# A change to a kernel

A Trainium2 kernel in Tile. Each change is traced through the code before it is run; then its result is given, and at the end why.

## The inputs

From the reference program:

~~~python
D_MODEL = 1024
BATCH = 1
SEQ = 512
DEPTH = 2
GRID_W = 64
CTX_LEN = 256
NORM_EPS = 1e-6
N_MOD = 6
POOL_WINDOWS = (2, 4, 8, 16)
POOL_GROUP = 64
POOL_WIDTH = POOL_GROUP * len(POOL_WINDOWS)
N_HEADS = 8
N_KV_HEADS = 2
HEAD_DIM = 64
Q_PER_KV = N_HEADS // N_KV_HEADS
ATTN_WIDTH = N_HEADS * HEAD_DIM
KV_WIDTH = N_KV_HEADS * HEAD_DIM
Q_BLOCK = 128
ROPE_THETA = 10000.0
HG_HEADS = 4
HG_DK = 64
HG_DV = 64
HG_WIDTH = HG_HEADS * HG_DK
HG_CHUNK = 16
D_FF = ((8 * D_MODEL + 3 * 256 - 1) // (3 * 256)) * 256
IN_SIZES = (POOL_WIDTH,
            ATTN_WIDTH, KV_WIDTH, KV_WIDTH,
            HG_WIDTH, HG_WIDTH,
            HG_WIDTH, HG_WIDTH,
            HG_WIDTH,
            D_MODEL, D_MODEL, D_MODEL)
IN_WIDTH = sum(IN_SIZES)
IN_SPLITS = tuple(int(s) for s in np.cumsum(IN_SIZES)[:-1])
kernel_name = "hybrid_pool_gqa_hgrn2_dit_trunk"
_drawn_inputs = setup_inputs
def setup_inputs(seed: int = 0) -> dict:
    key = jax.random.key(seed)
    ks = jax.random.split(key, 24)
    f32 = jnp.float32
    nrm = lambda k, shape, s: jax.random.normal(k, shape, f32) * s
    return {
        'x': nrm(ks[0], (BATCH, SEQ, D_MODEL), 1.0),
        'c': nrm(ks[1], (BATCH, D_MODEL), 1.0),
        'ctx': nrm(ks[2], (BATCH, CTX_LEN, D_MODEL), 1.0),
        'c_ctx': nrm(ks[3], (D_MODEL,), 1.0),
        'w_ada': nrm(ks[4], (DEPTH, D_MODEL, N_MOD * D_MODEL), 0.5 * D_MODEL ** -0.5),
        'b_ada': nrm(ks[5], (DEPTH, N_MOD * D_MODEL), 0.01),
        'norm1_w': 1.0 + nrm(ks[6], (DEPTH, D_MODEL), 0.02),
        'w_in': nrm(ks[7], (DEPTH, D_MODEL, IN_WIDTH), D_MODEL ** -0.5),
        'pool_w': nrm(ks[8], (DEPTH, len(POOL_WINDOWS), POOL_GROUP, POOL_GROUP), POOL_GROUP ** -0.5),
        'pool_scale': 1.0 + nrm(ks[9], (DEPTH, POOL_WIDTH), 0.1),
        'q_norm_w': 1.0 + nrm(ks[10], (DEPTH, HEAD_DIM), 0.02),
        'k_norm_w': 1.0 + nrm(ks[11], (DEPTH, HEAD_DIM), 0.02),
        'hg_lb_logits': nrm(ks[12], (DEPTH, 2, HG_WIDTH), 0.5),
        'hg_norm_w': 1.0 + nrm(ks[13], (DEPTH, HG_DV), 0.02),
        'w_branch_pool': nrm(ks[14], (DEPTH, POOL_WIDTH, D_MODEL), POOL_WIDTH ** -0.5),
        'w_branch_attn': nrm(ks[15], (DEPTH, ATTN_WIDTH, D_MODEL), ATTN_WIDTH ** -0.5),
        'w_branch_hg': nrm(ks[16], (DEPTH, HG_WIDTH, D_MODEL), HG_WIDTH ** -0.5),
        'w_out': nrm(ks[17], (DEPTH, D_MODEL, D_MODEL), D_MODEL ** -0.5),
        'norm2_w': 1.0 + nrm(ks[18], (DEPTH, D_MODEL), 0.02),
        'w_ffn_in': nrm(ks[19], (DEPTH, D_MODEL, 2 * D_FF), D_MODEL ** -0.5),
        'w_ffn_out': nrm(ks[20], (DEPTH, D_FF, D_MODEL), D_FF ** -0.5),
    }
def setup_inputs(seed=0):
    import zlib
    import numpy as np
    out = dict(_drawn_inputs(seed))
    spreads = {}
    factors = {'ctx': 5.298,
     'b_ada': 3.652,
     'norm1_w': 6.532,
     'pool_scale': 2.673,
     'q_norm_w': 8.0,
     'k_norm_w': 8.0,
     'hg_norm_w': 8.0,
     'norm2_w': 6.79}
    for name, (base, spread) in spreads.items():
        noise = np.random.default_rng([zlib.crc32(name.encode()), seed]).standard_normal(out[name].shape)
        drawn = base * np.exp(spread * noise) if base else spread * noise
        out[name] = jnp.asarray(drawn.astype(out[name].dtype))
    for name, factor in factors.items():
        out[name] = (out[name] * factor).astype(out[name].dtype)
    return out
~~~

## The kernel

This version passes the check below. Parts that the changes do not touch are left out, as marked.

~~~python
from contextlib import ExitStack
import concourse.bass as bass
import concourse.tile as tile
from concourse import mybir
from concourse._compat import with_exitstack
F32 = mybir.dt.float32
F32R = mybir.dt.float32r
I32 = mybir.dt.int32
U8 = mybir.dt.uint8
AF = mybir.ActivationFunctionType
ALU = mybir.AluOpType
AX = mybir.AxisListType
PSUM = bass.MemoryType.PSUM
P = 128
SEQ = 512
CTX = 256
TOK = SEQ + CTX
D = 1024
KD = D // P
DEPTH = 2
NH = 8
NKV = 2
HD = 64
D_FF = 2816
NF = D_FF // P
FPARTS = ((0, 8), (8, 7), (15, 7))
EPS = 1e-6
# ... lines 28 to 34 stand in the diff
    ps = a.ap[0][0]
    return bass.AP(
        tensor=a.tensor,
        offset=a.offset + p0 * ps + off,
        ap=[[ps, n]] + [list(x) for x in dims],
    )
@with_exitstack
def trunk_kernel(ctx: ExitStack, tc: tile.TileContext, io):
    nc = tc.nc
    cst = ctx.enter_context(tc.tile_pool(name="cst", bufs=1))
    pg = ctx.enter_context(tc.tile_pool(name="pg", bufs=NG))
    pw = ctx.enter_context(tc.tile_pool(name="pw", bufs=1))
    pt = ctx.enter_context(tc.tile_pool(name="pt", bufs=1))
    ps = ctx.enter_context(tc.tile_pool(name="ps", bufs=1, space=PSUM))
    dr = ctx.enter_context(tc.tile_pool(name="dr", bufs=1, space=bass.MemoryType.DRAM))
# ... lines 50 to 64 stand in the diff
        return t
    xt = []
    for i in range(KD // 2):
        t = gt(f"x0_{i}")
        nc.sync.dma_start(t, io["xT"][:, 2 * i : 2 * i + 2, :])
        xt.append(t)
    cvec = const("cvec", [P, KD, 2])
    b_ada = const("b_ada", [P, DEPTH, 48])
    normw = const("normw", [P, DEPTH, 2, KD])
    ident = const("ident", [P, P])
    lbl = const("lb", [P, DEPTH, 4])
    masks = cst.tile([P, 7, P], U8, name="masks_u8")
    mstage = pg.tile([P, 7, P], F32, tag="G", name="mstage", padded_shape=[P, 12, P])
    nc.gpsimd.dma_start(mstage, io["masks"])
# ... lines 79 to 89 stand in the diff
        x = pt.tile([P, n], F32, tag="rs_x", name="rs_x", bufs=3)
        y = pt.tile([P, n], I32, tag="rs_y", name="rs_y", bufs=3)
        t = pt.tile([P, n], F32, tag="rs_t", name="rs_t", bufs=3)
        nc.vector.tensor_scalar(x, ss, scale, EPS, ALU.mult, ALU.add)
        nc.vector.tensor_scalar(y, x.bitcast(I32), 1, None, ALU.logical_shift_right)
        nc.vector.tensor_scalar(y, y, -1.0, float(0x5F3759DF), ALU.mult, ALU.add)
        yf = y.bitcast(F32)
        for _ in range(3):
            nc.vector.scalar_tensor_tensor(t, yf, -0.5, yf, ALU.mult, ALU.mult)
# ... lines 99 to 144 stand in the diff
        sc = 8 if n == 0 else 32
        nc.vector.scalar_tensor_tensor(
            amul[l][:, n, 0:nvec, :],
            ada[l][:, 0:nvec, sc : sc + 8],
            1.0,
            normw[:, l, n, :].unsqueeze(1).to_broadcast([P, nvec, KD]),
            ALU.add,
            ALU.mult,
        )
    def xsl(x, d, a, b):
        return x[d // 2][:, d % 2, a:b]
    def norm(l, n, x, groups, h):
        for gi, (a, b) in enumerate(groups):
            w = b - a
            nt = w // P
            acc = t2("nacc", w)
            for d in range(KD):
                sq = acc if d == 0 else t2("nsq", w)
                nc.scalar.activation(sq, xsl(x, d, a, b), AF.Square)
                if d:
                    nc.vector.tensor_tensor(acc, acc, sq, ALU.add)
            tp = pm("nrm_t")
            for j in range(nt):
                nc.tensor.transpose(tp[:, j * P : (j + 1) * P], acc[:, j * P : (j + 1) * P], ident)
            ss = pt.tile([P, nt], F32, tag="nss", name="nss", bufs=2)
            nc.vector.tensor_reduce(ss, tp[:, :w].rearrange("p (j k) -> p j k", k=P), AX.X, ALU.add)
            r = rsqrt(ss, nt, 1.0 / D)
            rb = pm("nrm_b")
            for j in range(nt):
                nc.tensor.matmul(
                    rb[:, j * P : (j + 1) * P],
                    r[:, j : j + 1].to_broadcast([P, P]),
                    ident,
# ... lines 178 to 184 stand in the diff
                nc.vector.tensor_tensor(t, xsl(x, d, a, b), rb[:, :w], ALU.mult)
                nc.scalar.activation(
                    t,
                    t,
                    AF.Identity,
                    bias=ada[l][:, v, sh + d : sh + d + 1],
                    scale=amul[l][:, n, v, d : d + 1],
                )
                split(h[d][:, 0, a:b], h[d][:, 1, a:b], t)
    def split(hi, lo, src):
        nc.scalar.copy(hi, src)
        nc.vector.tensor_tensor(lo, src, hi.bitcast(F32), ALU.subtract)
    def load_w(src, kc, ncol=P):
        pad = [P, 1024 // ncol, ncol]
        hp = pad[1] // 2
        hi = pw.tile([P, kc, ncol], F32R, tag="wh", name="wh", bufs=3, padded_shape=pad)
        lo = pw.tile([P, kc, ncol], F32R, tag="wl", name="wl", bufs=3, padded_shape=pad)
        for k in range(0, kc, hp):
            n = min(hp, kc - k)
            raw = pw.tile([P, n, ncol], F32, tag="wr", name="wr", bufs=3, padded_shape=[P, hp, ncol])
# ... lines 205 to 227 stand in the diff
        return [(t[:, 0], t[:, 1]) for t in tiles]
    lbs = cst.tile([P, 2, 4], F32, name="lbs")
    def lower_bounds():
        m = pt.tile([P, 4], F32, tag="lbm", name="lbm")
        e = pt.tile([P, 2, 4], F32, tag="lbe", name="lbe")
        s = pt.tile([P, 4], F32, tag="lbsum", name="lbsum")
        nc.vector.tensor_tensor(m, lbl[:, 0], lbl[:, 1], ALU.max)
        nc.vector.tensor_tensor(e, lbl, m.unsqueeze(1).to_broadcast([P, 2, 4]), ALU.subtract)
        nc.scalar.activation(e, e, AF.Exp)
        nc.vector.tensor_tensor(s, e[:, 0], e[:, 1], ALU.add)
# ... lines 238 to 256 stand in the diff
                nc.sync.dma_start(xs[:, 2 * i : 2 * i + 2, :], x[i][:, :, :SEQ])
        def cm(i):
            return load_w(io["w_cm"][l, i], KD)
        hv = gt("hv", [P, 6, 256])
        vhl = gt("vhl", [P, 6, NKV, P], F32R)
        kab = [gt(f"kab{i}", [P, 2, TOK], F32R) for i in range(NKV)]
        def hg_proj(j):
            qd = gt("qd")
# ... lines 265 to 296 stand in the diff
                    km = t3("km")
                    nc.scalar.copy(
                        km[:, :qtok].rearrange("p (b q i) -> p b q i", q=2, i=m),
                        view(k2, 0, P, 0, [[2 * m, qtok // (2 * m)], [TOK + m, 2], [1, m]]),
                    )
                for c0, cn in chunk_sets:
                    o = pm("lv")
                    for c in range(c0, c0 + cn):
                        for hh in range(2):
                            r = slice(64 * hh, 64 * hh + 64)
                            tok = slice(c * P, (c + 1) * P)
                            if lev:
                                lhs = km[r, tok]
# ... lines 310 to 312 left out
                            else:
                                lhs = qd[r, 1, tok]
# ... lines 315 to 317 left out
                    src = o.rearrange("p (h c t) -> p h c t", h=2, c=4)[:, :, :cn]
                    dst = at[:, :, c0 : c0 + cn]
                    if lev:
                        mk = masks[:, lev - 1].unsqueeze(1).unsqueeze(1).to_broadcast([P, 2, cn, P])
                        nc.vector.copy_predicated(dst, mk, src)
                    else:
                        nc.scalar.copy(dst, src)
                if not lev:
                    continue
# ... lines 327 to 355 stand in the diff
            us = {}
            for c0, cn in ((4, 2), (0, 4)):
                o = pm("ktp")
                for a in range(2):
# ... lines 360 to 377 left out
                for a, order in ((0, (4, 5, 0, 1, 2, 3)), (1, (5, 4, 3, 2, 1, 0))):
                    for i in range(5):
# ... lines 380 to 383 left out
                        for hh in range(2):
                            r = slice(64 * hh, 64 * hh + 64)
                            src = u_[r, oo + 64 * hh : oo + 64 * hh + 64]
                            dst = st[r, a, cnext, r]
                            if i == 0:
                                nc.vector.tensor_copy(dst, src)
# ... lines 390 to 396 stand in the diff
                w = cn * P
                o = po("hgo")
                for c in range(c0, c0 + cn):
                    oo = slice((c - c0) * P, (c - c0 + 1) * P)
# ... lines 401 to 412 left out
                    for hh in range(2):
# ... lines 414 to 416 left out
                            at[:, hh, c],
                            start=False,
                            stop=True,
# ... lines 420 to 426 stand in the diff
                    )
                sq = t2("hsq", 512)
                nc.scalar.activation(sq[:, :w], tp[:, :w], AF.Square)
                ss = pt.tile([P, 8], F32, tag="hss", name="hss", bufs=2)
                nc.vector.tensor_reduce(
                    ss[:, : 2 * cn], sq[:, :w].rearrange("p (c k) -> p c k", k=HD), AX.X, ALU.add
                )
                r = rsqrt(ss[:, : 2 * cn], 2 * cn, 1.0 / HD)
                on = t2("on", 512)
                nc.vector.tensor_tensor(
                    on[:, :w].rearrange("p (c k) -> p c k", k=HD),
                    tp[:, :w].rearrange("p (c k) -> p c k", k=HD),
# ... lines 439 to 456 stand in the diff
                )
                split(hgo[j][:, 0, s : s + w], hgo[j][:, 1, s : s + w], sg[:, s : s + w])
        def tm_weights(i):
            out = []
            for kp in range(2):
                hl = load_w(io["w_tm"][l, i, kp], 4, 256)
                out += [(hl[0][:, k], hl[1][:, k]) for k in range(4)]
            return out
        def tm(wts, t):
            o = pd("tm")
            for k in range(KD):
                for jj in range(3):
                    lhs = h[k][:, 1 if jj == 1 else 0, t * P : (t + 1) * P]
                    nc.tensor.matmul(
                        o[:, :256],
                        lhs,
                        wts[k][1 if jj == 2 else 0],
                        start=(k == 0 and jj == 0),
                        stop=(k == KD - 1 and jj == 2),
                    )
            return o
        def qk_norm(o, nh, t, which):
            w = nh * HD
            n = f"qk{which}"
            sq = t2("qsq", w)
            nc.scalar.activation(sq, o, AF.Square)
            ss = pt.tile([P, nh], F32, tag=n + "ss", name="qss", bufs=2)
            nc.vector.tensor_reduce(ss, sq.rearrange("p (h k) -> p h k", k=HD), AX.X, ALU.add)
            r = rsqrt(ss, nh, 1.0 / HD)
            if which == 0:
                nc.vector.tensor_scalar(r, r, HD ** -0.5, None, ALU.mult)
            v = t2("qv", w).rearrange("p (h k) -> p h k", k=HD)
            nc.vector.tensor_tensor(
# ... lines 490 to 496 stand in the diff
            s = sq.rearrange("p (h a f i) -> p h a f i", h=nh, a=2, f=2)
            v5 = v.rearrange("p h (a f i) -> p h a f i", a=2, f=2)
            for f in range(2):
                sn = rsin[:, t].rearrange("p (a f i) -> p a f i", a=2, f=2)[:, :, f]
                nc.vector.tensor_tensor(
                    s[:, :, :, f], v5[:, :, :, 1 - f], sn.unsqueeze(1).to_broadcast([P, nh, 2, 16]), ALU.mult
# ... lines 503 to 506 left out
        def tm_hv():
            wts = tm_weights(0)
# ... lines 509 to 511 left out
        def tm_kv():
            wts = tm_weights(1)
            for t in (4, 5, 0, 1, 2, 3):
                o = tm(wts, t)
                vv = o[:, 128:256].rearrange("p (g k) -> p g k", g=NKV)
                nc.scalar.copy(vhl[:, t, :, 0:HD], vv)
                nc.vector.tensor_tensor(
                    vhl[:, t, :, HD:P], vv, vhl[:, t, :, 0:HD].bitcast(F32), ALU.subtract
                )
                kv = qk_norm(o[:, 0:128], NKV, t, 1)
                kh = pt.tile([P, NKV, 2, 2, HD], F32R, tag="kh", name="kh", bufs=2)
# ... lines 523 to 529 stand in the diff
                        nc.tensor.transpose(
                            tp[:, oo : oo + P],
                            kh[:, g, a].rearrange("p d k -> p (d k)").bitcast(F32),
                            ident,
                        )
                for g in range(NKV):
                    nc.scalar.copy(
                        kab[g][:, :, t * P : (t + 1) * P],
                        tp[:, g * 256 : g * 256 + 256].rearrange("p (a t) -> p a t", a=2),
                    )
        def tm_q(hq, qt):
            wts = tm_weights(2 + hq)
            for t in range(nqt):
                o = tm(wts, t)
                q = qk_norm(o[:, :256], NH // 2, t, 0)
                qh = pt.tile([P, NH // 2, 2, HD], F32R, tag="kh", name="qh", bufs=2)
                split(qh[:, :, 0], qh[:, :, 1], q)
                tp = po("qtr")
                for hd in range(NH // 2):
                    nc.tensor.transpose(
                        tp[:, hd * P : (hd + 1) * P],
                        qh[:, hd].rearrange("p d k -> p (d k)").bitcast(F32),
                        ident,
                    )
                for i in range(2):
                    nc.scalar.copy(
                        qt[2 * hq + i][:, :, t * P : (t + 1) * P],
                        tp[:, i * 256 : (i + 1) * 256].rearrange("p (a t) -> p a t", a=2),
                    )
        def attn_pair(i, qt):
            a32 = t3("a32")
            for hh in range(2):
# ... lines 562 to 565 left out
                for t0, nt, k0, nk in units:
                    nkeys = nk * P
                    pts = [gt("ptp", [P, 2, 3, 256], F32R) for _ in range((nk + 2) // 3)]
                    for t in range(t0, t0 + nt):
                        s = pm("s")
                        lhs = qt[i][:, hh, t * P : (t + 1) * P]
                        for a in range(2):
# ... lines 573 to 576 left out
                            for oo, s0, s1 in rng:
                                nc.tensor.matmul(
                                    s[:, oo : oo + s1 - s0],
                                    lhs,
                                    kab[g][:, a, s0:s1],
                                    start=(a == 0),
                                    stop=(a == 1),
                                )
# ... lines 585 to 607 stand in the diff
                    for kt_ in range(nk):
                        for b in range(2):
                            nc.tensor.matmul(
                                o[:, :w],
                                vhl[:, k0 + kt_, g],
# ... lines 613 to 617 left out
                    dst = a32[r, t0 * P : t0 * P + w]
                    nc.scalar.copy(dst, o[64:128, :w])
                    nc.vector.tensor_tensor(dst, o[0:64, :w], dst, ALU.add)
            out = gt(f"ao{i}", dtype=F32R)
            split(out[:, 0, :qtok], out[:, 1, :qtok], a32[:, :qtok])
# ... lines 623 to 628 stand in the diff
                wd = SEQ + 16 if last else TOK + 32
                u, sa, sb = (
                    pg.tile([P, TOK + 32], F32, tag="G", name=n_, padded_shape=[P, 2 * TOK])
# ... lines 632 to 660 left out
                for (s, e), off in segs:
                    ii = slice(off + 8, off + 8 + e - s)
# ... lines 663 to 669 left out
                    for p_, c_ in ((off + 8, 1), (off + e - s, 9)):
                        nc.vector.tensor_tensor(
                            sb[:, p_ : p_ + 8], sb[:, p_ : p_ + 8], prc[:, j, c_ : c_ + 8], ALU.mult
                        )
# ... lines 674 to 680 stand in the diff
                    )
# ... lines 682 to 720 stand in the diff
            if d % 2 == 0:
                y32.append(gt("y32"))
            yd = y32[d // 2][:, d % 2, :qtok]
            nc.vector.tensor_tensor(yd, gates[0][:, :qtok], gates[1][:, :qtok], ALU.add)
            nc.vector.tensor_tensor(yd, yd, gates[2][:, :qtok], ALU.add)
        for d in range(KD):
            yt = gt(f"y{d}", dtype=F32R)
            split(yt[:, 0, :qtok], yt[:, 1, :qtok], y32[d // 2][:, d % 2, :qtok])
            y.append(yt)
        x = []
        for i in range(KD // 2):
            t = gt(f"xr_{i}")
            if l == 0:
                nc.sync.dma_start(t, io["xT"][:, 2 * i : 2 * i + 2, :])
            else:
                nc.sync.dma_start(t[:, :, :SEQ], xs[:, 2 * i : 2 * i + 2, :])
            x.append(t)
# ... lines 738 to 778 stand in the diff
    c = {}
    c["ident"] = np.eye(P, dtype=f)
    i = np.arange(P)
    m = np.zeros((P, 7, P), f)
    for lev in range(7):
# ... lines 784 to 798 left out
    for gi, w in enumerate(POOL_WINDOWS):
# ... lines 800 to 805 left out
def _layout(inp):
# ... lines 807 to 820 left out
    po, hq, zf, zb, hg, gp = 0, 8, 12, 14, 16, 18
# ... lines 822 to 839 left out
    pw = np.zeros((DEPTH, 2, P, P), np.float32)
    for gi in range(4):
# ... lines 842 to 850 left out
def kernel(**inputs):
# ... lines 852 to 856 left out
    io = {
        k: nc.dram_tensor(k + "_dram", v.shape, mybir.dt.from_np(v.dtype), kind="ExternalInput").ap()
        for k, v in arrays.items()
    }
    io["out"] = nc.dram_tensor("out_dram", (P, KD, SEQ), F32, kind="ExternalOutput").ap()
# ... lines 862 to 866 left out
~~~

## The check

Each version is built for the chip and then run in the instruction-level simulator with its race detector on. The run must end, and the outputs must be finite and agree with the reference within bounds. A version can fail by a data race, a semaphore race, a deadlock, NaN or inf, wrong values, a read of memory that it has not written, or a refusal by the build. The simulator fills memory that was never written with NaN and refuses most reads of bytes that still belong to an earlier tile. Tile gives a tile its slot at its first write; tiles of one tag take their slots in the order in which the code first writes them, while other ready work may be reordered; a deadlock over slots is found when the kernel is built.

## Change 1, to the kernel above

~~~diff
--- before.py
+++ after.py
@@ -28,7 +28,7 @@
 LAT = (0, SEQ)
 CT = (SEQ, TOK)
 N_CM = 34
-NG = 20
+NG = 22
 POOL_WINDOWS = (2, 4, 8, 16)
 def view(t, p0, n, off, dims):
     a = t[:]
@@ -50,15 +50,15 @@
     def gt(name, shape=(P, 2, TOK), dtype=F32):
         return pg.tile(list(shape), dtype, tag="G", name=name)
     def t2(name, n, dtype=F32):
-        return pt.tile([P, n], dtype, tag="t2", name=name, bufs=5, padded_shape=[P, 512])
+        return pt.tile([P, n], dtype, tag="t2", name=name, bufs=4, padded_shape=[P, 512])
     def t3(name):
         return pt.tile([P, TOK], F32, tag="t3", name=name, bufs=4)
     def pd(name):
-        return ps.tile([P, 512], F32, tag="d", name=name, bufs=3)
+        return ps.tile([P, 512], F32, tag="d", name=name, bufs=2)
     def pm(name):
         return ps.tile([P, 1024], F32, tag="m", name=name, bufs=2)
     def po(name):
-        return ps.tile([P, 512], F32, tag="o", name=name, bufs=1)
+        return ps.tile([P, 512], F32, tag="t", name=name, bufs=2)
     def const(name, shape, dtype=F32):
         t = cst.tile(list(shape), dtype, tag=name, name=name)
         nc.gpsimd.dma_start(t, io[name])
@@ -79,11 +79,9 @@
     nc.vector.tensor_copy(masks, mstage)
     rcos = const("rcos", [P, 4, HD])
     rsin = const("rsin", [P, 4, HD])
-    qkn = const("qkn", [P, DEPTH, 2, HD])
     hgn = const("hgn", [P, DEPTH])
     pscale = const("pscale", [P, DEPTH, 2])
     prc = const("prc", [P, 2, 17])
-    poolw = const("poolw", [P, DEPTH, 2, P])
     cs = cst.tile([P, KD, 2], F32, name="cs")
     nc.scalar.activation(cs, cvec, AF.Silu)
     def rsqrt(ss, n, scale):
@@ -99,46 +97,37 @@
             nc.vector.tensor_tensor(t, t, x, ALU.mult)
             nc.vector.scalar_tensor_tensor(yf, t, 1.5, yf, ALU.add, ALU.mult)
         return yf
-    def adaln(l, chunks, nvec):
-        for c in chunks:
-            for g in range(4):
-                cg = 4 * c + g
-                acc = [
-                    pt.tile([P, 256], F32, tag=f"acc{v}", name="acc", bufs=1) for v in range(nvec)
-                ]
-                for kh in range(4):
-                    w = pw.tile([P, 2, 256], F32, tag="wa", name="wa", bufs=2)
-                    nc.sync.dma_start(w, io["w_ada"][l, cg][:, kh * 512 : (kh + 1) * 512])
-                    for k in range(2):
-                        kk = 2 * kh + k
-                        for v in range(nvec):
-                            s = cs[:, kk, v : v + 1]
-                            if kk == 0:
-                                nc.vector.tensor_scalar(acc[v], w[:, k], s, None, ALU.mult)
-                            else:
-                                nc.vector.scalar_tensor_tensor(
-                                    acc[v], w[:, k], s, acc[v], ALU.mult, ALU.add
-                                )
-                tp = po("ada_t")
+    def ada_cg(l, cg, nvec):
+        acc = [pt.tile([P, 256], F32, tag=f"acc{v}", name="acc", bufs=1) for v in range(nvec)]
+        for kh in range(4):
+            w = pw.tile([P, 2, 256], F32, tag="wa", name="wa", bufs=2)
+            nc.sync.dma_start(w, io["w_ada"][l, cg][:, kh * 512 : (kh + 1) * 512])
+            for k in range(2):
+                kk = 2 * kh + k
                 for v in range(nvec):
-                    for j in range(2):
-                        b = 2 * v + j
-                        nc.tensor.transpose(
-                            tp[:, b * P : (b + 1) * P], acc[v][:, j * P : (j + 1) * P], ident
-                        )
-                nc.vector.tensor_reduce(
-                    ada[l][:, 0:nvec, 2 * cg : 2 * cg + 2],
-                    tp[:, : nvec * 256].rearrange("p (v j k) -> p v j k", v=nvec, j=2),
-                    AX.X,
-                    ALU.add,
-                )
-            sl = slice(8 * c, 8 * c + 8)
-            nc.vector.tensor_tensor(
-                ada[l][:, 0:nvec, sl],
-                ada[l][:, 0:nvec, sl],
-                b_ada[:, l, sl].unsqueeze(1).to_broadcast([P, nvec, 8]),
-                ALU.add,
-            )
+                    s = cs[:, kk, v : v + 1]
+                    if kk == 0:
+                        nc.vector.tensor_scalar(acc[v], w[:, k], s, None, ALU.mult)
+                    else:
+                        nc.vector.scalar_tensor_tensor(acc[v], w[:, k], s, acc[v], ALU.mult, ALU.add)
+        tp = po("ada_t")
+        for v in range(nvec):
+            for j in range(2):
+                b = 2 * v + j
+                nc.tensor.transpose(
+                    tp[:, b * P : (b + 1) * P], acc[v][:, j * P : (j + 1) * P], ident
+                )
+        sl = slice(2 * cg, 2 * cg + 2)
+        dst = ada[l][:, 0:nvec, sl]
+        nc.vector.tensor_reduce(
+            dst,
+            tp[:, : nvec * 256].rearrange("p (v j k) -> p v j k", v=nvec, j=2),
+            AX.X,
+            ALU.add,
+        )
+        nc.vector.tensor_tensor(
+            dst, dst, b_ada[:, l, sl].unsqueeze(1).to_broadcast([P, nvec, 2]), ALU.add
+        )
     ada = [cst.tile([P, 2, 48], F32, tag=f"ada{l}", name=f"ada{l}") for l in range(DEPTH)]
     amul = [cst.tile([P, 2, 2, KD], F32, tag=f"amul{l}", name=f"amul{l}") for l in range(DEPTH)]
     def modmul(l, n, nvec):
@@ -178,7 +167,7 @@
                     start=True,
                     stop=True,
                 )
-            v = 0 if a == 0 else 1
+            v = 1 if a >= SEQ else 0
             sh = 0 if n == 0 else 24
             for d in range(KD):
                 t = t2("nt", w)
@@ -205,23 +194,29 @@
             nc.sync.dma_start(raw, src[:, k * ncol : (k + n) * ncol])
             split(hi[:, k : k + n], lo[:, k : k + n], raw)
         return hi, lo
-    def dense(wts, acts, groups, evac, pool=pd):
-        outs = [pool("dn") for _ in groups]
+    def dgroup(wts, acts, grp, evac):
+        s, e = grp
+        o = pd("dn")
         nk = len(wts)
         for i, (w, a) in enumerate(zip(wts, acts)):
             for j in range(3):
-                lhs = w[1] if j == 2 else w[0]
-                x = a[1] if j == 1 else a[0]
-                for o, (s, e) in zip(outs, groups):
-                    nc.tensor.matmul(
-                        o[:, : e - s],
-                        lhs,
-                        x[:, s:e],
-                        start=(i == 0 and j == 0),
-                        stop=(i == nk - 1 and j == 2),
-                    )
-        for o, (s, e) in zip(outs, groups):
-            evac(o[:, : e - s], s, e)
+                nc.tensor.matmul(
+                    o[:, : e - s],
+                    w[1] if j == 2 else w[0],
+                    (a[1] if j == 1 else a[0])[:, s:e],
+                    start=(i == 0 and j == 0),
+                    stop=(i == nk - 1 and j == 2),
+                )
+        evac(o[:, : e - s], s, e)
+    def dense(wts, acts, groups, evac):
+        for g in groups:
+            dgroup(wts, acts, g, evac)
+    def dense_list(jobs):
+        for early in (True, False):
+            for w, acts, groups, ev in jobs:
+                for gi, g in enumerate(groups):
+                    if early == (gi + 1 < len(groups)):
+                        dgroup(w, acts, g, ev)
     def wk(hl, n):
         return [(hl[0][:, k], hl[1][:, k]) for k in range(n)]
     def ak(tiles):
@@ -238,19 +233,50 @@
         nc.vector.reciprocal(s, s)
         nc.vector.tensor_tensor(lbs[:, 0], e[:, 1], s, ALU.mult)
         nc.vector.tensor_tensor(lbs[:, 1], e[:, 0], s, ALU.mult)
-    adaln(0, (1, 0), 2)
+    for c in (1, 0):
+        acc = pm("ada_p")
+        for g in range(4):
+            for kh in range(2):
+                w = pg.tile([P, 4, 256], F32, tag="G", name="wa0", padded_shape=[P, 6, 256])
+                nc.sync.dma_start(w, io["w_ada"][0, 4 * c + g][:, kh * 1024 : (kh + 1) * 1024])
+                for k in range(4):
+                    kk = 4 * kh + k
+                    nc.tensor.matmul(
+                        acc[0:2, g * 256 : (g + 1) * 256],
+                        cs[:, kk, :],
+                        w[:, k],
+                        start=(kk == 0),
+                        stop=(kk == KD - 1),
+                    )
+        tp = po("ada_t")
+        for hf in range(2):
+            row = t2("ada_r", 512)
+            nc.scalar.copy(row[0:2], acc[0:2, hf * 512 : (hf + 1) * 512])
+            for j in range(4):
+                nc.tensor.transpose(
+                    tp[:, (4 * hf + j) * 2 : (4 * hf + j) * 2 + 2], row[0:2, j * P : (j + 1) * P], ident[0:2, 0:2]
+                )
+        sl = slice(8 * c, 8 * c + 8)
+        nc.vector.tensor_tensor(
+            ada[0][:, :, sl],
+            tp[:, 0:16].rearrange("p (j v) -> p v j", v=2),
+            b_ada[:, 0, sl].unsqueeze(1).to_broadcast([P, 2, 8]),
+            ALU.add,
+        )
     modmul(0, 0, 2)
     lower_bounds()
     x = xt
     for l in range(DEPTH):
         last = l == DEPTH - 1
-        qgroups = [LAT] if last else [LAT, CT]
-        agroups = [LAT, CT]
+        qgroups = [LAT] if last else [CT, LAT]
+        agroups = [CT, LAT]
         qtok = SEQ if last else TOK
         nqt = qtok // P
         h = [gt(f"h{l}_{d}", dtype=F32R) for d in range(KD)]
         norm(l, 0, x, agroups, h)
         ha = ak(h)
+        qkn = cst.tile([P, 2, HD], F32, tag="qkn", name="qkn")
+        nc.gpsimd.dma_start(qkn, io["qkn"][:, l])
         if l:
             xs = dr.tile([P, KD, SEQ], F32, name="xs")
             for i in range(KD // 2):
@@ -265,32 +291,30 @@
             q2 = gt("q2")
             k2 = gt("k2")
             f2 = gt("f2")
+            jobs = []
             for dirn in range(2):
-                ai = 1 - dirn
-                ki = dirn
-                lb = lbs[:, 0, 2 * dirn + j : 2 * dirn + j + 1]
-                ol = lbs[:, 1, 2 * dirn + j : 2 * dirn + j + 1]
-                def ev(o, s, e):
-                    f = f2[:, ai, s:e]
-                    k = k2[:, ki, s:e]
+                def ev(o, s, e, dirn=dirn):
+                    lb = lbs[:, 0, 2 * dirn + j : 2 * dirn + j + 1]
+                    ol = lbs[:, 1, 2 * dirn + j : 2 * dirn + j + 1]
+                    f = f2[:, 1 - dirn, s:e]
+                    k = k2[:, dirn, s:e]
                     nc.scalar.activation(f, o, AF.Sigmoid)
                     nc.scalar.activation(k, o, AF.Sigmoid, scale=-1.0)
                     if l:
                         nc.vector.tensor_scalar(f, f, ol, lb, ALU.mult, ALU.add)
                         nc.vector.tensor_scalar(k, k, ol, None, ALU.mult)
-                dense(wk(cm(3 * j + dirn), KD), ha, agroups, ev)
+                jobs.append((wk(cm(3 * j + dirn), KD), ha, agroups, ev))
             def evq(o, s, e):
                 nc.scalar.copy(qd[:, 0, s:e], o)
                 nc.vector.tensor_tensor(q2[:, 0, s:e], f2[:, 0, s:e], qd[:, 0, s:e], ALU.mult)
                 nc.vector.tensor_tensor(q2[:, 1, s:e], f2[:, 1, s:e], qd[:, 0, s:e], ALU.mult)
                 nc.vector.tensor_tensor(qd[:, 1, s:e], k2[:, 0, s:e], k2[:, 1, s:e], ALU.add)
-            dense(wk(cm(3 * j + 2), KD), ha, qgroups, evq)
+            jobs.append((wk(cm(3 * j + 2), KD), ha, qgroups, evq))
+            dense_list(jobs)
             return qd, q2, k2, f2
         chunk_sets = [(0, 4)] if last else [(0, 4), (4, 2)]
         def hg_mix(j, qd, q2, k2, f2):
             at = gt("at", [P, 2, 6, P])
-            pp = f2
-            nb = TOK
             for lev in range(8):
                 m = 1 << (lev - 1) if lev else 0
                 if lev:
@@ -327,29 +351,15 @@
                 nb2 = TOK // (2 * m)
                 nq2 = qtok // (2 * m)
                 oq = view(q2, 0, P, 0, [[2 * m, nq2], [TOK + m, 2], [1, m]])
-                iq = view(pp, 0, P, 1, [[2, nq2], [nb - 1, 2], [0, m]])
+                iq = view(f2, 0, P, m, [[2 * m, nq2], [TOK - m, 2], [0, m]])
                 nc.vector.tensor_tensor(oq, oq, iq, ALU.mult)
-                if m == 1:
-                    for a, pa in ((0, 1), (1, 0)):
-                        ok = view(k2, 0, P, a * TOK + a, [[2, nb2]])
-                        ik = view(f2, 0, P, pa * TOK + pa, [[2, nb2]])
-                        nc.vector.tensor_tensor(ok, ok, ik, ALU.mult)
-                else:
-                    ok = view(k2, 0, P, 0, [[2 * m, nb2], [TOK + m, 2], [1, m]])
-                    ik = view(pp, 0, P, nb + 1, [[2, nb2], [nb - 1, 2], [0, m]])
+                for a, pa in ((0, 1), (1, 0)):
+                    ok = view(k2, 0, P, a * (TOK + m), [[2 * m, nb2], [1, m]])
+                    ik = view(f2, 0, P, pa * TOK + pa * m, [[2 * m, nb2], [0, m]])
                     nc.vector.tensor_tensor(ok, ok, ik, ALU.mult)
-                big = 3 * TOK // (2 if lev % 2 else 4)
-                np_ = pt.tile(
-                    [P, 3 * nb2], F32, tag=f"pp{lev % 2}", name="pp", padded_shape=[P, big]
-                ).rearrange("p (a b) -> p a b", a=3)
-                na = 2 if m == 1 else 3
-                pv = view(pp, 0, P, 0, [[nb, na], [2, nb2]])
-                pv1 = view(pp, 0, P, 1, [[nb, na], [2, nb2]])
-                nc.vector.tensor_tensor(np_[:, :na], pv, pv1, ALU.mult)
-                if m == 1:
-                    nc.scalar.copy(np_[:, 2], np_[:, 0])
-                pp = np_
-                nb = nb2
+                pv = view(f2, 0, P, 0, [[TOK, 2], [2 * m, nb2]])
+                pv1 = view(f2, 0, P, m, [[TOK, 2], [2 * m, nb2]])
+                nc.vector.tensor_tensor(pv, pv, pv1, ALU.mult)
             kt = gt("kt", [P, 2, 6, P])
             st = gt("st", [P, 2, 6, P])
             nc.gpsimd.memset(st, 0.0)
@@ -390,7 +400,7 @@
                             else:
                                 pa = 1 if a == 0 else 0
                                 nc.vector.scalar_tensor_tensor(
-                                    dst, st[r, a, c, r], pp[r, pa, c : c + 1], src, ALU.mult, ALU.add
+                                    dst, st[r, a, c, r], f2[r, pa, c * P : c * P + 1], src, ALU.mult, ALU.add
                                 )
             res = []
             for c0, cn in chunk_sets:
@@ -420,7 +430,7 @@
                         )
                 o32 = t2("o32", 512)
                 nc.scalar.copy(o32[:, :w], o[:, :w])
-                tp = pm("hgt")
+                tp = po("hgt")
                 for c in range(cn):
                     nc.tensor.transpose(
                         tp[:, c * P : (c + 1) * P], o32[:, c * P : (c + 1) * P], ident
@@ -439,18 +449,20 @@
                     r.unsqueeze(2).to_broadcast([P, 2 * cn, HD]),
                     ALU.mult,
                 )
-                tb = pm("hgb")
+                tb = po("hgb")
                 for c in range(cn):
                     nc.tensor.transpose(tb[:, c * P : (c + 1) * P], on[:, c * P : (c + 1) * P], ident)
                 res.append((tb, c0 * P, w))
             return res
         hgo = [gt(f"hgo{j}", dtype=F32R) for j in range(2)]
-        def hg_read(j, res):
+        def hg_gate(j):
             sg = t3("sg")
             dense(
                 wk(cm(6 + j), KD), ha, qgroups,
                 lambda o, s, e: nc.scalar.activation(sg[:, s:e], o, AF.Silu),
             )
+            return sg
+        def hg_read(j, res, sg):
             for tb, s, w in res:
                 nc.vector.scalar_tensor_tensor(
                     sg[:, s : s + w], tb[:, :w], hgn[:, l : l + 1], sg[:, s : s + w], ALU.mult, ALU.mult
@@ -490,7 +502,7 @@
                 v, o.rearrange("p (h k) -> p h k", k=HD), r.unsqueeze(2).to_broadcast([P, nh, HD]), ALU.mult
             )
             nc.vector.tensor_tensor(
-                v, v, qkn[:, l, which].unsqueeze(1).to_broadcast([P, nh, HD]), ALU.mult
+                v, v, qkn[:, which].unsqueeze(1).to_broadcast([P, nh, HD]), ALU.mult
             )
             if t >= 4:
                 return v
@@ -523,7 +535,7 @@
                 bc = kv.unsqueeze(2).to_broadcast([P, NKV, 2, HD])
                 nc.scalar.copy(kh[:, :, 0], bc)
                 nc.vector.tensor_tensor(kh[:, :, 1], bc, kh[:, :, 0].bitcast(F32), ALU.subtract)
-                tp = pm("ktr")
+                tp = po("ktr")
                 for g in range(NKV):
                     for a in range(2):
                         oo = (2 * g + a) * P
@@ -585,23 +597,27 @@
                         nm = pt.tile([P, 1], F32, tag="nm", name="nm", bufs=4)
                         nc.vector.tensor_reduce(nm, s[:, :nkeys], AX.X, ALU.max, negate=True)
                         e = t3("e")
-                        nc.scalar.activation(e[:, :nkeys], s[:, :nkeys], AF.Exp, bias=nm)
                         den = pt.tile([P, 1], F32, tag="den", name="den", bufs=4)
-                        nc.vector.tensor_reduce(den, e[:, :nkeys], AX.X, ALU.add)
+                        nc.scalar.activation(e[:, :nkeys], s[:, :nkeys], AF.Exp, bias=nm, accum_out=den)
                         nc.vector.reciprocal(den, den)
-                        nc.scalar.activation(e[:, :nkeys], e[:, :nkeys], AF.Copy, scale=den)
-                        tp = pm("ptr")
-                        for kt_ in range(nk):
-                            nc.tensor.transpose(
-                                tp[:, kt_ * P : (kt_ + 1) * P], e[:, kt_ * P : (kt_ + 1) * P], ident
-                            )
+                        if t % 2:
+                            nc.scalar.activation(e[:, :nkeys], e[:, :nkeys], AF.Copy, scale=den)
+                        else:
+                            nc.vector.tensor_scalar(e[:, :nkeys], e[:, :nkeys], den, None, ALU.mult)
                         qs = slice((t - t0) * P, (t - t0 + 1) * P)
                         for b, k1 in enumerate(range(0, nk, 3)):
                             kn = min(3, nk - k1)
+                            tp = po("ptr")
+                            for kt_ in range(kn):
+                                nc.tensor.transpose(
+                                    tp[:, kt_ * P : (kt_ + 1) * P],
+                                    e[:, (k1 + kt_) * P : (k1 + kt_ + 1) * P],
+                                    ident,
+                                )
                             split(
                                 pts[b][:, 0, :kn, qs],
                                 pts[b][:, 1, :kn, qs],
-                                tp[:, k1 * P : (k1 + kn) * P].rearrange("p (k q) -> p k q", q=P),
+                                tp[:, : kn * P].rearrange("p (k q) -> p k q", q=P),
                             )
                     o = po("pv")
                     w = nt * P
@@ -623,6 +639,8 @@
             return out
         def pool_branch():
             outs = []
+            poolw = t2("poolw", 2 * P).rearrange("p (a b) -> p a b", a=2)
+            nc.sync.dma_start(poolw, io["poolw"][:, l])
             for j in range(2):
                 out = gt(f"po{j}", dtype=F32R)
                 segs = [(LAT, 0)] if last else [(LAT, 0), (CT, SEQ + 16)]
@@ -674,7 +692,7 @@
                     nc.vector.tensor_tensor(sb[:, ii], sb[:, ii], u[:, ii], ALU.subtract)
                     o = po("pool")
                     nc.tensor.matmul(
-                        o[:, : e - s], poolw[:, l, j], sb[:, ii], start=True, stop=True
+                        o[:, : e - s], poolw[:, j], sb[:, ii], start=True, stop=True
                     )
                     nc.scalar.activation(
                         sa[:, ii], o[:, : e - s], AF.Copy, scale=pscale[:, l, j : j + 1]
@@ -682,39 +700,46 @@
                     split(out[:, 0, s:e], out[:, 1, s:e], sa[:, ii])
                 outs.append(out)
             return outs
-        pr = [hg_proj(0)]
+        def gate(d, b, raw):
+            sg = pt.tile([P, TOK], F32, tag="gate", name="gate", bufs=3)
+            f = AF.Identity if raw else AF.Sigmoid
+            dense(
+                wk(cm(10 + 3 * d + b), KD), ha, qgroups,
+                lambda o, s, e: nc.scalar.activation(sg[:, s:e], o, f),
+            )
+            return sg
+        pr0 = hg_proj(0)
         tm_hv()
-        r0 = hg_mix(0, *pr[0])
-        hg_read(0, r0)
-        p1 = hg_proj(1)
-        r1 = hg_mix(1, *p1)
-        hg_read(1, r1)
+        pr1 = hg_proj(1)
+        sgs = [hg_gate(j) for j in range(2)]
+        r0 = hg_mix(0, *pr0)
+        hg_read(0, r0, sgs[0])
         tm_kv()
-        qt = []
+        r1 = hg_mix(1, *pr1)
+        hg_read(1, r1, sgs[1])
+        qt = [gt(f"qt{i}", [P, 2, TOK], F32R) for i in range(4)]
+        for hq in range(2):
+            tm_q(hq, qt)
         ao = []
-        for hq in range(2):
-            qt += [gt(f"qt{i}", [P, 2, TOK], F32R) for i in range(2)]
-            tm_q(hq, qt)
-            ao += [attn_pair(2 * hq + i, qt) for i in range(2)]
+        for i in range(4):
+            ao.append(attn_pair(i, qt))
+            if l == 0:
+                for cg in range(8 + 3 * i, 11 + 3 * i):
+                    ada_cg(0, cg, 2)
+        if l == 0:
+            modmul(0, 1, 2)
+        early = [gate(0, b, True) for b in range(3)]
         pouts = pool_branch()
-        adaln(l, (2, 3, 4, 5), 1 if last else 2)
-        modmul(l, 1, 1 if last else 2)
         bacts = [ak(pouts), ak(ao), ak(hgo)]
         y = []
         y32 = []
         for d in range(KD):
-            gates = []
-            for b in range(3):
-                sg = pt.tile([P, TOK], F32, tag="gate", name="gate", bufs=3)
-                dense(
-                    wk(cm(10 + 3 * d + b), KD), ha, qgroups,
-                    lambda o, s, e: nc.scalar.copy(sg[:, s:e], o),
-                )
-                gates.append(sg)
+            gates = [gate(d, b, False) for b in range(3)] if d else early
             wb = wk(load_w(io["w_br"][l, d], KD), KD)
             for b, (k0, kn) in enumerate(((0, 2), (2, 4), (6, 2))):
                 sg = gates[b]
-                nc.scalar.activation(sg[:, :qtok], sg[:, :qtok], AF.Sigmoid)
+                if d == 0:
+                    nc.scalar.activation(sg[:, :qtok], sg[:, :qtok], AF.Sigmoid)
                 def ev(o, s, e):
                     nc.vector.tensor_tensor(sg[:, s:e], o, sg[:, s:e], ALU.mult)
                 dense(wb[k0 : k0 + kn], bacts[b], qgroups, ev)
@@ -738,41 +763,71 @@
         ya = ak(y)
         def resid(x, d, gcol):
             def ev(o, s, e):
-                v = 0 if s == 0 else 1
+                v = 1 if s >= SEQ else 0
                 xx = xsl(x, d, s, e)
                 nc.vector.scalar_tensor_tensor(
                     xx, o, ada[l][:, v, gcol + d : gcol + d + 1], xx, ALU.mult, ALU.add
                 )
             return ev
-        for d in range(KD):
-            dense(wk(load_w(io["w_o"][l, d], KD), KD), ya, qgroups, resid(x, d, 16))
+        two = [(0, 256), (256, SEQ)] if last else [CT, LAT]
+        def dense_seq(jobs, split_tail):
+            n = len(jobs) - (3 if split_tail else 0)
+            for ld, acts, ev in jobs[:n]:
+                dense(ld(), acts, qgroups, ev)
+            dense_list([(ld(), acts, two, ev) for ld, acts, ev in jobs[n:]])
+        dense_seq(
+            [
+                (lambda d=d: wk(load_w(io["w_o"][l, d], KD), KD), ya, resid(x, d, 16))
+                for d in range(KD)
+            ],
+            True,
+        )
         h2 = [gt(f"h2{l}_{d}", dtype=F32R) for d in range(KD)]
-        norm(l, 1, x, qgroups, h2)
+        norm(l, 1, x, two, h2)
         h2a = ak(h2)
+        todo = []
         if not last:
-            adaln(l + 1, (1, 0), 2)
-            modmul(l + 1, 0, 2)
+            todo = [(0, cg, 2) for cg in range(20, 24)] + [
+                (1, cg, 2 if cg < 8 else 1) for cg in range(24)
+            ]
         for f0, fn in FPARTS:
             g = []
+            jobs = []
             for i in range(f0, f0 + fn):
                 sa = pt.tile([P, TOK], F32, tag="gate", name="sa", bufs=3)
-                dense(
-                    wk(load_w(io["w_f1"][l, 2 * i], KD), KD), h2a, qgroups,
-                    lambda o, s, e: nc.scalar.activation(sa[:, s:e], o, AF.Silu),
-                )
                 gg = gt("g", dtype=F32R)
-                def ev(o, s, e):
+                def eva(o, s, e, sa=sa):
+                    nc.scalar.activation(sa[:, s:e], o, AF.Silu)
+                def evb(o, s, e, sa=sa, gg=gg):
                     nc.vector.tensor_tensor(sa[:, s:e], o, sa[:, s:e], ALU.mult)
                     split(gg[:, 0, s:e], gg[:, 1, s:e], sa[:, s:e])
-                dense(wk(load_w(io["w_f1"][l, 2 * i + 1], KD), KD), h2a, qgroups, ev)
+                jobs.append((2 * i, eva))
+                jobs.append((2 * i + 1, evb))
                 g.append(gg)
+            ldf = lambda i: wk(load_w(io["w_f1"][l, i], KD), KD)
+            n0 = 3 if f0 == 0 else 0
+            dense_list([(ldf(i), h2a, two, ev) for i, ev in jobs[:n0]])
+            for n, (i, ev) in enumerate(jobs[n0:]):
+                dense(ldf(i), h2a, qgroups, ev)
+                if n % 3 != 2 and todo:
+                    ada_cg(*todo.pop(0))
             ga = ak(g)
-            for d in range(KD):
-                w = wk(load_w(io["w_f2"][l, f0 * KD * P * P + d * fn * P * P :][: fn * P * P].rearrange("(p c) -> p c", p=P), fn), fn)
-                dense(w, ga, qgroups, resid(x, d, 40))
-                if last and f0 + fn == NF:
-                    nc.sync.dma_start(io["out"][:, d], xsl(x, d, 0, SEQ))
-_SHAPES = {}
+            def ldo(d):
+                src = io["w_f2"][l, f0 * KD * P * P + d * fn * P * P :][: fn * P * P]
+                return wk(load_w(src.rearrange("(p c) -> p c", p=P), fn), fn)
+            def evo(d):
+                r = resid(x, d, 40)
+                def ev(o, s, e):
+                    r(o, s, e)
+                    if last and f0 + fn == NF:
+                        nc.sync.dma_start(io["out"][:, d, s:e], xsl(x, d, s, e))
+                return ev
+            dense_seq(
+                [(lambda d=d: ldo(d), ga, evo(d)) for d in range(KD)],
+                f0 + fn == NF and not last,
+            )
+        if not last:
+            modmul(1, 0, 2)
 def _consts():
     import numpy as np
     f = np.float32
~~~

### Trace

1. Hunks in order.
- `NG` 20 to 22: tag "G".
- `t2` bufs 5 to 4, `pd` 3 to 2, `po` moves to tag "t" with bufs 2.
- The `qkn` and `poolw` constants go; `qkn` becomes a per-layer tile, `poolw` a `t2` tile.
- `adaln` becomes `ada_cg`, one column group `cg` at a time.
- `norm` picks `v` by `a >= SEQ`.
- `dense` splits into `dgroup`, `dense` and `dense_list`.
- Layer 0's chunks 1 and 0 are made by matmul into `pm`.
- Groups become `[CT, LAT]`.
- `hg_proj` batches its jobs; `hg_mix` drops `pp` and multiplies in place in `f2`.
- `hgt`, `hgb`, `ktr`, `ptr` move to `po`; `hg_gate` is split out.
- Attention uses `accum_out=den`.
- Main order: ada work moves into the attention loop and the FFN loops; the `modmul` calls move.
- `resid`, `dense_seq`, `two`, `ldo`, `evo` are new or reshaped.

2. Space. PSUM: "d" 2 banks, "m" 2 x 2, "t" 2, total 8, which fits exactly. SBUF: +2 x 6144 = +12288; minus 2048 (`t2`), 512 (`qkn`), 2048 (`poolw`), 2304 + 4608 (`pp0`, `pp1`) = 11520. Net +768 B. The total cannot be formed because not every constant's shape is printed.

3. Layer 0 adaln by matmul. `acc[0:2, g*256:(g+1)*256]`: g = 0, 1 in the first bank, 2, 3 in the second. Does `start` of g = 1 wipe g = 0? The Trainium skill's PSUM page says the start flag clears the bits of the bank, not the data, and g = 0 is finished by then. For kh = 1, k = 3, kk = 7 and stop is set. The source slice is 1024 columns = 4 k-blocks of 256, consistent with the old 512 = 2 blocks. Transposes go to `tp[:, 2*(4*hf+j)]`, 16 columns all written, and `"p (j v) -> p v j"` gives [P, 2, 8] for `sl`. Row index 2g+j matches the old `2*cg`. `row[0:2]` and `ident[0:2, 0:2]` agree in partitions. Correct.

4. Slots of "t" in `hg_mix`, layer 0, two chunk sets. First set: `o`, then `tp`, then `tb` takes the slot freed by `o`. `tb` is held in `res`. Second set: `o` takes the slot freed by `tp`, is copied to `o32`, frees it for `tp`, which is read by `on` and frees it for the second `tb`. With slots taken from a free pool, one slot circulates and the order can always advance; `hg_read` then frees both. Its `sg` already exists from `hg_gate`, so nothing else is awaited.

5. Slots of "G". Prologue: 4 `x0`, `mstage`, 16 `wa0`, 21. Layer body: 8 `h`, 4 + 4 of `pr0`/`pr1`, `hv`, then `at`, `kt`, `st`, then `hgo0`: 21 before releases. After it: 8 `h`, `hv`, 4 `pr1`, `hgo0`, `vhl`, 2 `kab`, three mix tiles, `hgo1`: 21. Attention: 8 `h` + 2 + 3 + at most 4 `qt` + 2 `ptp` + `ao`, below 22. Gates: 8 + 2 + 4 + 2 `po` + 4 `y32` = 20. FFN: 4 `x` + 8 `h2` + 8 `g` = 20, and later `g` wait on finished readers. No cycle appears among printed tiles.

6. `t3` has 4 slots: two `sg` held leave two for `km`. "wh" has 3: each `dense_list` here receives three loaded weights, all read before the next load. "gate" has 3: `early` holds three through the pool branch, and the d = 0 step consumes them.

7. In-place decay. Level m = 1: `iq` at a = 0 reads f2[0, 2b+1], at a = 1 reads f2[1, 2b]. Then `pv` at 2mb receives the product with `pv1` at 2mb+m. At m = 2 the block products lie at 0, 2, 4, ..., and `iq` reads 4b+2 and TOK+4b. Last, m = 64: products lie at 128b, which is `c * P` in the `st` update. `ik` for a = 0 is TOK + m, for a = 1 it is 0, as the old second and third planes gave. Output and first input of the product coincide exactly, and the second input is disjoint from the output. Sound.

8. `dense_list` order. For [CT, LAT] the early pass runs CT for both f/k jobs, then q; the late pass runs LAT likewise. `evq` reads `f2` and `k2` of the same range, already written. In layer 1 `qgroups = [LAT]` runs q in the late pass, third. `ev` binds `dirn` by default, `eva`/`evb` bind `sa`/`gg`. No stale closure.

9. Attention: `accum_out=den` writes [P, 1]; the activation table page says the accumulator output adds fp32 results along the free dimension. `den` as a pointer scalar on VectorE is legal. `ptr` tiles hold at most 3 x 128 columns.

10. Ada coverage. Layer 0: cg 0-7 in the prologue, 8-19 in the loop (i = 0: 8-10; i = 3: 17-19), 20-23 first in `todo`. Layer 1: 24 entries. Pops: 13 jobs give 9, 14 give 10, 14 give 10, total 29 against 28 entries. So all of `ada[1]` needed is written, and `resid(x, d, 40)` of layer 0 follows cg 23.

11. Now `amul`, which `modmul(l, n, nvec)` writes at `amul[l][:, n, 0:nvec, :]`. Is each (l, n) written?
- (0, 0): `modmul(0, 0, 2)`.
- (0, 1): `if l == 0: modmul(0, 1, 2)`.
- (1, 0): `if not last: modmul(1, 0, 2)`.
- (1, 1): the old line `modmul(l, 1, 1 if last else 2)` ran in both layers and is removed. No new line replaces it for l = 1, and the body of `modmul` is unchanged, with `sc = 8 if n == 0 else 32` handling a single n.

12. The reader: in layer 1 `norm(l, 1, x, two, h2)` executes `scale=amul[l][:, n, v, d : d + 1]` with l = 1, n = 1, v = 0. The tile `amul[1]` has a slot through the n = 0 write, but the bytes of n = 1 have no writer on any schedule. The `cst` pool gives it its own tag, so no earlier tile filled them. The read meets bytes never written, which the simulator holds as NaN.

13. Remaining: `qkn` in `cst` bufs 1 is refilled for layer 1 behind layer 0's readers; `poolw` is loaded before its matmul; `evo` stores each range after its `resid`. `v = 1 if s >= SEQ` is right for (256, 512). Nothing earlier breaks.

14. Weighing: the missing `modmul` for (1, 1) is certain on every schedule, and no build fault or deadlock was found ahead of it. The forecast is a stop at the read of unwritten `amul[1][:, 1]` in layer 1's second norm; a report as NaN is the nearest alternative for the same fault.

Verdict before the run: it reads memory that it has not written, or goes out of bounds (chance of passing: 3 in 100).

### Result

The version read memory that it had not written, or went out of bounds.

~~~text
RuntimeError: Attempt to read data for sbuf tensor amul1_109 (id: 26) accessed memory that's uninitialized
~~~

## Trying a fix

Steps 11 and 12 found this fault. The message's `amul1_109` is the tile `amul[1]`; its n = 1 half, read by layer 1's second `norm`, lost its writer with `modmul(l, 1, 1 if last else 2)`. The id 26 adds nothing further. `modmul(1, 1, 1)` must run once `ada[1]` is complete.

~~~diff
--- before.py
+++ after.py
@@ -829,4 +829,5 @@
         if not last:
             modmul(1, 0, 2)
+            modmul(1, 1, 1)
 def _consts():
     import numpy as np
~~~

`modmul(1, 1, 1)` reads `ada[1][:, 0:1, 32:40]`, column groups 16 to 19, all popped by then: 29 opportunities for 28 entries. It fills v = 0, the only v that layer 1's `two` ranges select. It takes no new tile or slot. The remaining risk is a value error anywhere, or a race in layer 1's feed-forward part, which the first stop may have hidden; that code largely repeats layer 0's, so passing is likely. Chance of passing: 88 in 100.

The patched version passed the check.

The patched version passed, so the write of plane n = 1 before layer 1's second `norm` is all that the check still lacked. That the rest of layer 1 is right is shown only for these inputs; the patched version was not run on a chip. The patch cures the fault and gives up no part of the change. The call could also stand in layer 1, before that `norm`, as `modmul(0, 1, 2)` does in layer 0.

## Why change 1 failed

For most reads, as for `norm`'s `scale` here, a plane that a reader reaches must have been written: a write to the other half of the same tile does not fill it. The check enforces this by the simulator's refusal of unwritten bytes. Before the change the call stood in the layer loop without a guard, so each layer wrote its own n = 1 plane.

A chip would be harmed too, by the code: the scale would be whatever those bytes held (not run).

The trace in hindsight. Steps 11 and 12 decided it: the list of the four (l, n) pairs left (1, 1) without a writer, and step 12 found its reader.

Step 6 has one false phrase, "each `dense_list` here receives three loaded weights". It is three or none: `dense_seq` without `split_tail` and the FFN parts with `n0 = 0` pass empty lists. Its slot conclusion stands.

Step 2 gives a false reason for not forming the total: the kernel and the diff print the shape of every constant that the printed code names. Only the left-out lines could hold further tiles.

Step 5 counted printed tiles only. That the failing version was built and reached this read settles the build doubts on space and slots in steps 2, 4 and 5. The pass of the patched version adds that the output values are within bounds. Step 14's alternative did not occur: the simulator refused the read and did not report NaN.

To carry over. When a change replaces a call made once per loop pass with calls guarded by the layer, list every (layer, plane) pair that is read later and find the call that writes each.
